# A change to a kernel

A Trainium2 kernel in raw Bass. Each change is traced through the code before it is run; then its result is given, and at the end why.

## The inputs

From the reference program:

~~~python
D_MODEL = 1024
BATCH = 1
SEQ = 512
DEPTH = 1
MEM_LEN = 256
ATTN_HEADS = 16
ATTN_KV_HEADS = 4
HEAD_DIM = 64
WINDOW = 128
BLOCK = 128
SSD_EXPAND = 2
D_INNER = SSD_EXPAND * D_MODEL
SSD_HEAD_DIM = 64
SSD_HEADS = D_INNER // SSD_HEAD_DIM
SSD_GROUPS = 8
D_STATE = 128
CONV_K = 5
CHUNK = 128
X_HEADS = 4
X_HEAD_DIM = 128
D_FF = 4 * D_MODEL
EPS = 1e-6
Q_W = ATTN_HEADS * HEAD_DIM
KV_W = ATTN_KV_HEADS * HEAD_DIM
BC_W = SSD_GROUPS * D_STATE
XBC_W = D_INNER + 2 * BC_W
DT_W = 2 * SSD_HEADS
GATE_W = 2 * D_MODEL
OFF_K = Q_W
OFF_V = OFF_K + KV_W
OFF_Z = OFF_V + KV_W
OFF_XBC = OFF_Z + D_INNER
OFF_DT = OFF_XBC + XBC_W
OFF_GATE = OFF_DT + DT_W
D_IN_PROJ = OFF_GATE + GATE_W
CHUNK_2 = 64
ROPE_THETA = 10000.0
A_HEADS = 8
A_DK = 64
A_DV = 64
CONV_K_2 = 4
B_HEADS = 8
B_KV_HEADS = 2
B_HD = 64
IDX_HEADS = 8
IDX_HD = 64
TOPK_MAX = 256
N_GROUPS = 4
EXPERTS_PER_GROUP = 4
N_EXPERTS = N_GROUPS * EXPERTS_PER_GROUP
TOPK_IN_GROUP = 2
D_EXPERT = 256
A_QK_W = A_HEADS * A_DK
def setup_inputs(seed=0):
    out = dict(first_inputs(seed))
    for name, value in second_inputs(seed + 1).items():
        if name != "x":
            out[name + "_2"] = value
    return out
def setup_inputs(seed=0):
    import zlib
    import numpy as np
    out = dict(_drawn_inputs(seed))
    spreads = {}
    factors = {'attn_sink': 7.432,
     'conv_b': 2.708,
     'd_skip': 3.666,
     'norm_cross': 5.583,
     'norm_mem': 5.48,
     'b_gate_2': 5.098,
     'a_norm_g_2': 3.445,
     'b_router_group_2': 27.217,
     'b_router_expert_2': 12.046,
     'final_norm_g_2': 8.0,
     'norm_ffn': 3.907,
     'norm2_g_2': 3.138}
    for name, (base, spread) in spreads.items():
        noise = np.random.default_rng([zlib.crc32(name.encode()), seed]).standard_normal(out[name].shape)
        drawn = base * np.exp(spread * noise) if base else spread * noise
        out[name] = jnp.asarray(drawn.astype(out[name].dtype))
    for name, factor in factors.items():
        out[name] = (out[name] * factor).astype(out[name].dtype)
    return out
~~~

## The kernel

This version passes the check below. Parts that the changes do not touch are left out, as marked.

~~~python
from contextlib import ExitStack
import numpy as np
import concourse.bass as bass
from concourse import mybir
ALU = mybir.AluOpType
ACT = mybir.ActivationFunctionType
F32 = mybir.dt.float32
I32 = mybir.dt.int32
F32R = mybir.dt.float32r
AX = mybir.AxisListType
P = 128
T = 512
NT = T // P
D = 1024
DC = D // P
BANK = 512
EPS = 1e-6
WIDE = 256
NEG = -1e30
MEM = 256
HEADS, KV_HEADS, HD = 16, 4, 64
D_INNER, SSD_HEADS, GROUPS, D_STATE, TAPS = 2048, 32, 8, 128, 5
GH = SSD_HEADS // GROUPS
GW = D_INNER // GROUPS
X_HEADS, XD = 4, 128
D_FF = 4096
OFF_K = HEADS * HD
OFF_V = OFF_K + KV_HEADS * HD
OFF_Z = OFF_V + KV_HEADS * HD
OFF_XBC = OFF_Z + D_INNER
OFF_DT = OFF_XBC + D_INNER + 2 * GROUPS * D_STATE
OFF_GATE = OFF_DT + 2 * SSD_HEADS
AH, AD, TAPS_2 = 8, 64, 4
BH, BKV = 8, 2
# ... lines 35 to 47 left out
    def __init__(self, tensor):
        self.hi, self.lo = tensor[:, 0], tensor[:, 1]
    def shaped(self, chunks, n):
        part = Pair.__new__(Pair)
        part.hi, part.lo = (t.rearrange("p a b -> p (a b)")[:, 0:chunks * n].rearrange("p (a b) -> p a b", a=chunks)
                            for t in (self.hi, self.lo))
        return part
class Core:
    def __init__(self, nc, ctx):
        self.nc, self.ctx = nc, ctx
        self.ps = ctx.enter_context(nc.psum_tensor("ps", [P, 8, BANK], F32))
        self.ring = ctx.enter_context(nc.sbuf_tensor("ring", [P, 2, 4096], F32))
# ... lines 60 to 62 left out
        self.top = 0
# ... lines 64 to 66 left out
        self.hi_made = self.semaphore("weights_hi_made")
        self.split = self.semaphore("weights_split")
        self.pair_hi = self.semaphore("activation_hi_made")
        self.pair_made = self.semaphore("activation_split")
        self.unit_ready = self.semaphore("product_ready")
        self.unit_stored = {e: self.semaphore(f"product_stored_{e}") for e in ("act", "dve")}
        self.followed = self.semaphore("product_followed")
        self.slots = self.units = self.chunks = self.follows = 0
        self.stored = {"act": 0, "dve": 0}
        self.fence = {e: self.semaphore(f"stage_done_{e}") for e in ("pe", "act", "dve", "pool")}
    def semaphore(self, name):
        return self.ctx.enter_context(self.nc.semaphore(name))
    def take_pair(self, chunks, n):
        size = 2 * chunks * n
        self.top = -(-self.top // 8) * 8
        assert self.top + size <= self.arena_size, (self.top, size)
        t = self.nc.alloc_sbuf_tensor_at(f"pair_{self.pairs}", [P, 2, chunks, n], F32R,
                                         offset=self.arena_at + 4 * self.top)
# ... lines 85 to 90 stand in the diff
        v = self.arena[:, self.top:self.top + n]
        self.top += n
        if len(shape) == 2:
            v = v.rearrange("p (a b) -> p a b", a=shape[0])
        elif len(shape) == 3:
            v = v.rearrange("p (a b c) -> p a b c", a=shape[0], b=shape[1])
        elif len(shape) == 4:
            v = v.rearrange("p (a b c d) -> p a b c d", a=shape[0], b=shape[1], c=shape[2])
        return v
    def finish(self, eng, name):
        eng.drain().then_inc(self.fence[name], 1)
    def begin(self, eng, stage):
        if stage:
            for other in self.fence.values():
                eng.wait_ge(other, stage)
def product(nc, out, lhs, rhs, start, stop):
    nc.tensor.matmul(out, lhs[1], rhs[0], start=start, stop=False)
    nc.tensor.matmul(out, lhs[0], rhs[1], start=False, stop=False)
# ... lines 109 to 127 stand in the diff
        chunks = follows = 0
        self.slot0, self.unit0, self.stored0 = core.slots, core.units, dict(core.stored)
        if start:
            core.chunks += start[2]
        self.chunk0, self.follow0, self.landed0 = core.chunks, core.follows, list(core.raw_count)
        for j in jobs:
            for i in range(j.slots):
                first = len(self.units)
                step = dict(j=j, i=i, first=first, needs=dict(count) if j.needs and i == 0 else None,
# ... lines 137 to 145 left out
        self.count, self.chunks, self.follows = count, chunks, follows
# ... lines 147 to 152 left out
        core.chunks += repeat * chunks
        core.follows += repeat * follows
# ... lines 155 to 160 stand in the diff
        with eng.Fori(0, self.repeat) as r:
# ... lines 162 to 166 left out
    def sync(self, sp):
        core = self.core
        if self.slot0:
            sp.wait_ge(core.split, self.slot0)
        if self.repeat == 1:
            for k in range(self.n):
                if k == self.RAW and self.params:
                    self.params(sp)
                self.load(sp, k, 0)
            if self.n <= self.RAW and self.params:
                self.params(sp)
        else:
            self.rounds(sp, lambda r: [self.load(sp, k, r) for k in range(self.n)])
# ... lines 180 to 192 left out
    def split_hi(self, act, k, r):
        core, n = self.core, self.width(k)
        par = k % self.RAW
        act.wait_ge(core.landed[par], self.landed0[par] + 16 * (k // self.RAW + 1) + 16 // self.RAW * self.n * r)
        act.activation(self.pair.hi[:, k % 2, 0:n], self.raw(k)[:, 0:n], ACT.Copy).then_inc(core.hi_made, 1)
    def split_lo(self, dve, k, r):
        core, n = self.core, self.width(k)
# ... lines 200 to 228 left out
    def source_lo(self, dve, k, r):
        if k < self.n and self.plan[k]["source"]:
            step = self.plan[k]
# ... lines 232 to 236 left out
    def multiply(self, pe, k, r):
        core, nc = self.core, self.core.nc
        step = self.plan[k]
        j, first = step["j"], step["first"]
        pe.wait_ge(core.split, self.slot0 + k + 1 + r * self.n)
        self.wait_needs(pe, step, r)
        w = [t[:, k % 2, 0:j.kc * j.cols].rearrange("p (k n) -> p k n", k=j.kc) for t in (self.pair.hi, self.pair.lo)]
        a = (j.act.hi, j.act.lo)
        for u in range(j.per_slot):
            m = first + u
            bank = m % self.BANKS
            if m >= self.BANKS or self.repeat > 1:
# ... lines 249 to 252 left out
                pe.wait_ge(core.unit_stored[e], self.stored0[e] + c + r * self.count[e])
                if f > 0:
                    pe.wait_ge(core.followed, self.follow0 + f + r * self.follows)
                else:
                    assert not self.units[m - self.BANKS][2] or m < self.BANKS and self.repeat == 1
# ... lines 258 to 263 stand in the diff
                    mm = product(nc, core.ps[0:width, bank, 0:j.nt], [x[:, c, u * P:u * P + width] for x in w],
                                 [x[:, c, 0:j.nt] for x in a], **flags)
# ... lines 266 to 277 stand in the diff
                    e, c, _ = self.units[m - j.per_slot]
                    eng.wait_ge(core.unit_stored[e], self.stored0[e] + c + r * self.count[e])
                j.store(eng, i, u, core.ps[:, m % self.BANKS, :], r).then_inc(core.unit_stored[name], 1)
            elif j.follow:
                eng.wait_ge(core.unit_stored["act"], self.stored0["act"] + self.units[m][1] + r * self.count["act"])
                j.follow(eng, i, u, r).then_inc(core.followed, 1)
        if k + 2 < self.n or self.repeat > 1:
            if name == "act":
                eng.wait_ge(core.unit_ready, self.unit0 + first + j.per_slot + r * len(self.units))
# ... lines 287 to 289 left out
        if k + 1 < self.n and self.plan[k + 1]["source"]:
            if name == "act":
                eng.wait_ge(core.unit_ready, self.unit0 + first + j.per_slot + r * len(self.units))
# ... lines 293 to 295 left out
    def scalar(self, act):
        self.split_hi(act, 0, 0)
        assert not (self.plan[0]["source"] and self.repeat > 1)
        self.start_hi(act)
# ... lines 300 to 305 stand in the diff
        self.start_lo(dve)
# ... lines 307 to 316 stand in the diff
def columns_of(w, kc, width, base=0, row0=0):
    view = w.rearrange("(k p) n -> p k n", p=P)
    return lambda i, r: view[:, row0:row0 + kc, base + i * width:base + (i + 1) * width]
def feature_norm(core, stage, src, gain, dst, nt=T):
    nc, ps = core.nc, core.ps
    mark = core.top
    sq = core.take(DC, nt)
    v, r, a = core.take(nt), core.take(nt), core.take(nt)
    core.top = mark
    squares, summed, var_ready, root_ready = core.norm_sems
    k = core.norms
    core.norms += 1
    def scalar(act):
        for c in range(DC):
            act.activation(sq[:, c, :], src[:, c, :], ACT.Square).then_inc(squares, 1)
        act.wait_ge(var_ready, k + 1)
        act.activation(r, v, ACT.Sqrt).then_inc(root_ready, 1)
    def tensor(pe):
        for c in range(DC):
            pe.wait_ge(squares, DC * k + c + 1)
            mm = nc.tensor.matmul(ps[:, 4, 0:nt], core.ones, sq[:, c, :], start=c == 0, stop=c == DC - 1)
        mm.then_inc(summed, 1)
    def vector(dve):
        dve.wait_ge(summed, k + 1)
        dve.tensor_scalar(v, ps[:, 4, 0:nt], 1.0 / D, EPS, ALU.mult, ALU.add).then_inc(var_ready, 1)
        dve.wait_ge(root_ready, k + 1)
        newton_rsqrt(core, dve, v, r, a)
        for c in range(DC):
# ... lines 345 to 350 stand in the diff
    dve.tensor_tensor(a, r, r, ALU.mult)
    dve.drain()
    dve.tensor_tensor(a, a, v, ALU.mult)
    dve.drain()
    dve.tensor_scalar(a, a, -0.5, 1.5, ALU.mult, ALU.add)
    dve.drain()
    dve.tensor_tensor(r, r, a, ALU.mult)
    dve.drain()
def mixer_kernel(nc, IN, out, debug):
    with ExitStack() as ctx:
        core = Core(nc, ctx)
        ps = core.ps
# ... lines 363 to 368 stand in the diff
        PROWS = 3
        rows = core.take(PROWS, P)
        cols = core.take(PROWS * P)
        col = {}
        pieces, at = [], 0
        for name, n in (("norm_mix", 8), ("norm_cross", 8), ("norm_mem", 8), ("norm_ffn", 8), ("norm_final", 8),
# ... lines 375 to 381 left out
            done = 0
            while done < n:
                m = min(n - done, P - at % P)
                pieces.append((rows[at % P:at % P + m, at // P, :], flat[done:done + m, :]))
                done, at = done + m, at + m
        assert at <= PROWS * P
        x_at = core.top
        xT = core.take(DC, T)
        hT = core.take(DC, T)
# ... lines 391 to 398 left out
        def stage_load():
# ... lines 400 to 419 left out
            def vector(dve):
                dve.memset(rows, 0.0).then_inc(s_prow, 1)
                for c in range(DC // 2):
                    dve.wait_ge(s_turned, c + 1)
                    dve.tensor_copy(xT[:, c, :], ps[:, c, :]).then_inc(s_copied, 1)
                dve.wait_ge(s_turned, DC + 1)
                dve.tensor_copy(cols, ps[:, 0, 0:PROWS * P]).then_inc(s_made, 1)
            def scalar(act):
                for c in range(DC // 2, DC):
                    act.wait_ge(s_turned, c + 1)
                    act.activation(xT[:, c, :], ps[:, c, :], ACT.Copy)
            def tensor(pe):
# ... lines 432 to 437 left out
                pe.wait_ge(s_small, 16 * len(pieces))
# ... lines 439 to 443 left out
        s_turned_to = sem("activations_turned")
        turns = [0]
        def turn(src, dst, chunks, nt=T):
            base = turns[0]
            turns[0] += chunks
            def tensor(pe):
                for c in range(chunks):
                    for t in range(nt // P):
                        mm = nc.tensor.transpose(ps[:, c, t * P:(t + 1) * P], src[:, t, c * P:(c + 1) * P], core.ident)
                    mm.then_inc(s_turned_to, 1)
            def vector(dve):
                for c in range(chunks):
# ... lines 456 to 474 stand in the diff
            return lambda eng, i, u, acc, r: eng.tensor_tensor(dst[:, i * per_slot + u, :], acc,
                                                               dst[:, i * per_slot + u, :], ALU.add)
        def gate_store(dst, bias=None):
            def store(eng, i, u, acc, r):
                m = i * 2 + u
                return eng.activation(dst[:, m, :], acc, ACT.Sigmoid, bias=0.0 if bias is None else bias[:, m:m + 1])
            return store
        def times_store(dst, gate, per_slot=2):
# ... lines 483 to 486 left out
        def add_times_store(dst, gate, scratch, per_slot=2, wait=None):
            def store(eng, i, u, acc, r):
                m = i * per_slot + u
                if wait:
                    eng.wait_ge(*wait)
                eng.tensor_tensor(scratch[:, u % 2, :], acc, gate[:, m, :], ALU.mult)
                eng.drain()
                return eng.tensor_tensor(dst[:, m, :], dst[:, m, :], scratch[:, u % 2, :], ALU.add)
            return store
        def broadcast(src, n):
# ... lines 497 to 502 stand in the diff
            kd = core.take(KV_HEADS, T)
            v = core.take(NT, KV_HEADS * HD)
            W = 3 * P
            dist = core.take(W)
            dist2 = core.take(W)
            sink = core.take(HEADS)
            above = core.top
            attn = core.take(NT, D)
# ... lines 511 to 516 stand in the diff
                for half in range(2):
                    for copy in range(2):
                        ins = eng.activation(kd[64 * copy:64 * copy + 64, 2 * u + half, :],
                                             acc[64 * half:64 * half + 64, :], ACT.Copy)
                return ins
# ... lines 522 to 536 stand in the diff
             out_stored) = mix_sems
            first_sp = first["sp"]
            def sync(sp):
                sp.dma_start(sink, broadcast(IN["attn_sink"], HEADS)).then_inc(s_sink, 16)
                first_sp(sp)
            first["sp"] = sync
            def pool(gp):
# ... lines 544 to 550 left out
                                 pattern=[[-1, W]], channel_multiplier=1)
# ... lines 552 to 643 stand in the diff
                dve.tensor_scalar(a, x, -1.0, None, ALU.mult)
# ... lines 645 to 666 left out
            def scalar(act):
                act.wait_ge(r0, base + 1)
                act.activation(u, u, ACT.Exp).then_inc(r1, 1)
            return vector, scalar
        ssdT = None
        def stages_ssd():
            mark = core.top
# ... lines 674 to 676 left out
            H = SSD_HEADS
# ... lines 678 to 681 left out
            whole = core.take(2, NT, H)
            bias, alog = core.take(2, H), core.take(2, H)
# ... lines 684 to 689 left out
            s_par, sp0, sp1, s_a, s_exp, s_a_ready, s_sums = (
# ... lines 691 to 701 stand in the diff
            def sync(sp):
                core.begin(sp, before)
# ... lines 704 to 711 stand in the diff
                for c in range(NT):
# ... lines 713 to 722 left out
                                                       in1=alog[:, d, :], op0=ALU.mult, op1=ALU.mult)
# ... lines 724 to 732 stand in the diff
                soft_a(act)
                act.wait_ge(s_sums, 1)
                flat = lambda t: t.rearrange("p d c h -> p (d c h)")
# ... lines 736 to 744 stand in the diff
                for bank, masks in ((0, (LE, GE)), (1, (core.ones, core.ones)), (2, (GT, LT))):
# ... lines 746 to 1119 left out
            def ssd_pool(gp):
                with gp.Fori(0, GROUPS) as g:
                    def steps(n):
# ... lines 1123 to 1145 left out
                    ins.then_inc(diag_done, 1)
# ... lines 1147 to 1175 stand in the diff
            memT = core.take(DC, MEM)
# ... lines 1177 to 1180 left out
            pr, pt = core.take(3, MEM), core.take(2, MEM)
            U = X_HEADS * NT
            shift, total, den = (core.take(U) for _ in range(3))
            above = core.top
            mt = core.take(MT, D)
            s_mem, normed = sem("memory_landed"), sem("cross_probs_normed")
            (scores_ready, scores_read, shift_ready, probs_ready, probs_turned, turned_copied, out_ready,
             out_stored) = mix_sems
            U0 = HEADS * NT
            before = len(stages)
# ... lines 1191 to 1284 left out
        ROUNDS = 4
# ... lines 1286 to 1359 left out
            def scalar(act):
                act.wait_ge(pads, 1)
                first_act(act)
            first["act"] = scalar
            first_dve = first["dve"]
            def vector(dve):
                dve.memset(up[:, :, 0:PAD], 0.0).then_inc(pads, 1)
                first_dve(dve)
# ... lines 1368 to 1877 left out
            def vector(dve):
                first_dve(dve)
                angle_vector(dve)
# ... lines 1881 to 2074 left out
        def stages_moe():
# ... lines 2076 to 2247 left out
            yield Project(core, weights, [j for e in range(PER) for j in expert(e)] +
                               [down(IN["w_exp_down_2"][0].rearrange("e f n -> (e f) n"), expT)],
                               repeat=ROUNDS, start=(hP, hT, DC)).programs()
        def stages_store():
            mark = core.top
# ... lines 2253 to 2256 left out
            def tensor(pe):
                for c in range(DC):
                    for t in range(NT):
                        mm = nc.tensor.transpose(ps[:, c, t * P:(t + 1) * P], hT[:, c, t * P:(t + 1) * P], core.ident)
                    mm.then_inc(f_turned, 1)
            def vector(dve):
                for c in range(0, DC, 2):
                    dve.wait_ge(f_turned, c + 1)
                    dve.tensor_copy(final[:, :, c * P:(c + 1) * P], ps[:, c, :].rearrange("p (t n) -> p t n", t=NT))
            def scalar(act):
                for c in range(1, DC, 2):
                    act.wait_ge(f_turned, c + 1)
                    act.activation(final[:, :, c * P:(c + 1) * P], ps[:, c, :].rearrange("p (t n) -> p t n", t=NT),
                                   ACT.Copy)
            yield dict(pe=tensor, dve=vector, act=scalar)
            before = len(stages)
# ... lines 2273 to 2277 left out
            yield dict(sp=sync)
# ... lines 2279 to 2299 stand in the diff
        for st in stages_ssd():
            run(st)
        core.top = mark2 = core.top - DC * T
# ... lines 2303 to 2312 left out
        core.top = mark2
        for st in stages_moe():
            run(st)
        core.top = mark2
# ... lines 2317 to 2359 left out
    arrays, IN = {}, {}
# ... lines 2361 to 2363 left out
        IN[name] = nc.dram_tensor(f"in_{name}", a.shape, mybir.dt.from_np(a.dtype), kind="ExternalInput").ap()
# ... lines 2365 to 2372 left out
~~~

## The check

Each version is built for the chip and then run in the instruction-level simulator with its race detector on. The run must end, and the outputs must be finite and agree with the reference within bounds. A version can fail by a data race, a semaphore race, a deadlock, NaN or inf, wrong values, a read of memory that it has not written, or a refusal by the build. The simulator fills memory that was never written with NaN and refuses most reads of bytes that still belong to an earlier tile.

## Change 1, to the kernel above

~~~diff
--- before.py
+++ after.py
@@ -85,6 +85,11 @@
         self.pairs += 1
         self.top += size
         return Pair(t)
+    def pair_at(self, at, chunks, n):
+        top, self.top = self.top, at
+        pair = self.take_pair(chunks, n)
+        self.top = top
+        return pair
     def take(self, *shape):
         n = int(np.prod(shape))
         assert self.top + n <= self.arena_size, (self.top, n)
@@ -109,19 +114,28 @@
     return nc.tensor.matmul(out, lhs[0], rhs[0], start=False, stop=stop)
 class Job:
     def __init__(self, kind, weights, act, kc, cols, slots, store, on="act", nt=T, needs=False, source=None,
-                 follow=None, with_last=False):
+                 follow=None, with_last=False, fresh=None):
         self.kind, self.weights, self.act, self.kc, self.cols = kind, weights, act, kc, cols
         self.slots, self.store, self.on, self.nt, self.needs = slots, store, on, nt, needs
-        self.source, self.follow, self.with_last = source, follow, with_last
+        self.source, self.follow, self.with_last, self.fresh = source, follow, with_last, fresh
         self.per_slot = -(-cols // P) if kind == "features" else nt // P
         assert kc * cols <= Project.SLOT
         assert not follow or on == "act"
+class Beside:
+    def __init__(self, steps, **engines):
+        self.steps, self.engines = steps, engines
+        self.done = dict.fromkeys(engines, 0)
+    def upto(self, name, eng, n):
+        while name in self.engines and self.done[name] < min(n, self.steps):
+            self.engines[name](eng, self.done[name])
+            self.done[name] += 1
 class Project:
     BANKS = 4
     SLOT = 2048
     RAW = 4
-    def __init__(self, core, weights, jobs, repeat=1, start=None, params=None):
+    def __init__(self, core, weights, jobs, repeat=1, start=None, params=None, lead=None, beside=None):
         self.core, self.repeat, self.pair, self.start = core, repeat, weights, start
+        self.lead, self.beside = lead or {}, beside
         self.plan, self.units = [], []
         self.params = params
         count = {"act": 0, "dve": 0}
@@ -155,6 +169,15 @@
         for e in count:
             core.stored[e] += repeat * count[e]
         assert repeat == 1 or (self.n % self.RAW == 0 and len(self.units) % self.BANKS == 0)
+        assert not beside or repeat == 1
+        self.pieces = sum(p["j"].per_slot * p["j"].kc for p in self.plan)
+    def steps_by(self, pieces):
+        return -(-self.beside.steps * pieces // self.pieces)
+    def aside(self, name, eng, pieces):
+        if self.beside:
+            self.beside.upto(name, eng, self.steps_by(pieces))
+    def pieces_before(self, k, u):
+        return sum(p["j"].per_slot * p["j"].kc for p in self.plan[:k]) + u * self.plan[k]["j"].kc
     def rounds(self, eng, body):
         if self.repeat == 1:
             return body(0)
@@ -258,6 +281,8 @@
             for c in range(j.kc):
                 if step["source"] and u == 0:
                     pe.wait_ge(core.pair_made, self.chunk0 + step["chunks"] + c + 1 + r * self.chunks)
+                if j.fresh and step["i"] == 0 and u == 0:
+                    pe.wait_ge(core.pair_made, j.fresh + c + 1)
                 flags = dict(start=c == 0, stop=c == j.kc - 1)
                 if j.kind == "features":
                     width = min(P, j.cols - u * P)
@@ -266,12 +291,15 @@
                 else:
                     mm = product(nc, core.ps[:, bank, 0:j.cols], [x[:, c, u * P:(u + 1) * P] for x in a],
                                  [x[:, c, :] for x in w], **flags)
-            mm.then_inc(core.unit_ready, 1)
+                if c == j.kc - 1:
+                    mm.then_inc(core.unit_ready, 1)
+                self.aside("pe", pe, self.pieces_before(k, u) + c + 1)
     def put(self, eng, name, k, r):
         core, step = self.core, self.plan[k]
         j, i, first = step["j"], step["i"], step["first"]
         for u in range(j.per_slot):
             m = first + u
+            self.aside(name, eng, self.pieces_before(k, u + 1))
             if j.on == name:
                 eng.wait_ge(core.unit_ready, self.unit0 + m + 1 + r * len(self.units))
                 if j.with_last:
@@ -300,6 +328,8 @@
         self.source_hi(act, 0, 0)
         if self.n > 1:
             self.split_hi(act, 1, 0)
+        if "act" in self.lead:
+            self.lead["act"](act)
         self.rounds(act, lambda r: [self.put(act, "act", k, r) for k in range(self.n)])
     def vector(self, dve):
         self.split_lo(dve, 0, 0)
@@ -307,10 +337,14 @@
         self.source_lo(dve, 0, 0)
         if self.n > 1:
             self.split_lo(dve, 1, 0)
+        if "dve" in self.lead:
+            self.lead["dve"](dve)
         self.rounds(dve, lambda r: [self.put(dve, "dve", k, r) for k in range(self.n)])
     def tensor(self, pe):
         if self.start:
             pe.wait_ge(self.core.pair_made, self.chunk0)
+        if "pe" in self.lead:
+            self.lead["pe"](pe)
         self.rounds(pe, lambda r: [self.multiply(pe, k, r) for k in range(self.n)])
     def programs(self):
         return dict(sp=self.sync, pe=self.tensor, act=self.scalar, dve=self.vector)
@@ -345,6 +379,45 @@
             dve.scalar_tensor_tensor(out=dst[:, c, :], in0=src[:, c, :], scalar=gain[:, c:c + 1], in1=r,
                                      op0=ALU.mult, op1=ALU.mult)
     return dict(act=scalar, pe=tensor, dve=vector)
+def norm_pair(core, src, gain, whole, pair, may_write):
+    nc, ps, nt = core.nc, core.ps, T
+    sq = core.take(DC, nt)
+    v, r, a = core.take(nt), core.take(nt), core.take(nt)
+    squares, summed, var_ready, root_ready = core.norm_sems
+    k = core.norms
+    core.norms += 1
+    chunk0 = core.chunks
+    core.chunks += DC
+    scaled0 = core.scaled_count
+    core.scaled_count += DC
+    def scalar(act):
+        for c in range(DC):
+            act.activation(sq[:, c, :], src[:, c, :], ACT.Square).then_inc(squares, 1)
+        act.wait_ge(var_ready, k + 1)
+        act.activation(r, v, ACT.Sqrt).then_inc(root_ready, 1)
+        act.wait_ge(*may_write)
+        for c in range(DC):
+            act.wait_ge(core.scaled, scaled0 + c + 1)
+            act.activation(pair.hi[:, c, :], whole[:, c, :], ACT.Copy).then_inc(core.pair_hi, 1)
+    def tensor(pe):
+        for c in range(DC):
+            pe.wait_ge(squares, DC * k + c + 1)
+            mm = nc.tensor.matmul(ps[:, 4, 0:nt], core.ones, sq[:, c, :], start=c == 0, stop=c == DC - 1)
+        mm.then_inc(summed, 1)
+    def vector(dve):
+        dve.wait_ge(summed, k + 1)
+        dve.tensor_scalar(v, ps[:, 4, 0:nt], 1.0 / D, EPS, ALU.mult, ALU.add).then_inc(var_ready, 1)
+        dve.wait_ge(root_ready, k + 1)
+        newton_rsqrt(core, dve, v, r, a)
+        for c in range(DC + 1):
+            if c < DC:
+                dve.scalar_tensor_tensor(out=whole[:, c, :], in0=src[:, c, :], scalar=gain[:, c:c + 1], in1=r,
+                                         op0=ALU.mult, op1=ALU.mult).then_inc(core.scaled, 1)
+            if c:
+                dve.wait_ge(core.pair_hi, chunk0 + c)
+                dve.tensor_tensor(pair.lo[:, c - 1, :], whole[:, c - 1, :], pair.hi[:, c - 1, :].bitcast(F32),
+                                  ALU.subtract).then_inc(core.pair_made, 1)
+    return dict(act=scalar, pe=tensor, dve=vector), chunk0
 def newton_rsqrt(core, dve, v, r, a):
     dve.reciprocal(r, r)
     dve.drain()
@@ -363,6 +436,7 @@
         sem = core.semaphore
         core.norm_sems = [core.semaphore(n) for n in ("squares_ready", "squares_summed", "variance_ready", "root_ready")]
         core.norms = 0
+        core.scaled, core.scaled_count = core.semaphore("norm_scaled"), 0
         core.ident = core.take(P)
         core.ones = core.take(P)
         LE, GT, LT, GE = (core.take(P) for _ in range(4))
@@ -456,19 +530,21 @@
                     dve.wait_ge(s_turned_to, base + c + 1)
                     dve.tensor_copy(dst[:, c, :], ps[:, c, 0:nt])
             return dict(pe=tensor, dve=vector)
-        def project(jobs, params=None):
+        def project(jobs, params=None, lead=None, beside=None):
             mark = core.top
-            n = max(j.source.shape[1] * j.source.shape[2] for j in jobs)
-            act, weights = core.take_pair(1, n), core.take_pair(2, Project.SLOT)
+            n = max([j.source.shape[1] * j.source.shape[2] for j in jobs if j.source is not None] or [0])
+            act, weights = n and core.take_pair(1, n), core.take_pair(2, Project.SLOT)
             core.top = mark
             last = None
             for j in jobs:
+                if j.act:
+                    continue
                 same = j.source is last
                 last = j.source
                 j.act = act.shaped(j.kc, j.nt)
                 if same:
                     j.source = None
-            return Project(core, weights, jobs, params=params).programs()
+            return Project(core, weights, jobs, params=params, lead=lead, beside=beside).programs()
         def copy_store(dst, scale=1.0, per_slot=2):
             return lambda eng, i, u, acc, r: eng.activation(dst[:, i * per_slot + u, :], acc, ACT.Copy, scale=scale)
         def add_store(dst, per_slot=2):
@@ -497,6 +573,10 @@
             return bass.AP(src.tensor, src.offset, [[0, P], [1, n]])
         mix_sems = [sem(f"attention_{n}") for n in ("scores_ready", "scores_read", "shift_ready", "probs_ready",
                                                     "probs_turned", "turned_copied", "mix_ready", "mix_stored")]
+        x_parked = nc.dram_tensor("x_parked", (P, DC, T), F32, kind="Internal").ap()
+        gate_parked = nc.dram_tensor("gate_parked", (P, DC, T), F32, kind="Internal").ap()
+        s_x_parked, s_gate_parked = sem("x_stream_parked"), sem("gate_parked")
+        hP1 = core.pair_at(x_at, DC, T)
         def stage_attention():
             mark = core.top
             qT = core.take(DC, T)
@@ -511,6 +591,9 @@
             s, pr, pt = core.take(3, W), core.take(3, W), core.take(2, W)
             U = HEADS * NT
             top, shift, total, esink, den = (core.take(U) for _ in range(5))
+            gate = core.take(DC, T)
+            staged = core.take(2, T)
+            beside_at = core.top
             core.top = above
             w = IN["w_in"][0]
             def k_store(eng, i, u, acc, r):
@@ -522,15 +605,18 @@
             def dt_store(eng, i, u, acc, r):
                 n = 2 * SSD_HEADS
                 return eng.activation(dt_raw[:, u * n:(u + 1) * n], acc[:, 0:n], ACT.Copy)
-            jobs = [Job("features", columns_of(w, DC, 256), None, DC, 256, 4, copy_store(qT, HD ** -0.5),
-                             source=hT),
-                    Job("features", columns_of(w, DC, 256, OFF_K), None, DC, 256, 1, k_store, source=hT),
-                    Job("tokens", columns_of(w, DC, 256, OFF_V), None, DC, 256, 1,
-                             lambda eng, i, u, acc, r: eng.activation(v[:, u, :], acc[:, 0:256], ACT.Copy),
-                             source=hT),
-                    Job("tokens", columns_of(w, DC, WIDE, OFF_DT), None, DC, WIDE, 1, dt_store,
-                        source=hT)]
-            first = project(jobs)
+            lead, fresh = norm_pair(core, xT, col["norm_mix"], hT, hP1, (s_x_parked, 16))
+            jobs = [Job("features", columns_of(w, DC, 256), hP1, DC, 256, 4, copy_store(qT, HD ** -0.5),
+                        fresh=fresh),
+                    Job("features", columns_of(w, DC, 256, OFF_K), hP1, DC, 256, 1, k_store),
+                    Job("tokens", columns_of(w, DC, 256, OFF_V), hP1, DC, 256, 1,
+                             lambda eng, i, u, acc, r: eng.activation(v[:, u, :], acc[:, 0:256], ACT.Copy)),
+                    Job("tokens", columns_of(w, DC, WIDE, OFF_DT), hP1, DC, WIDE, 1, dt_store)]
+            before = len(stages)
+            def park_x(sp):
+                core.begin(sp, before)
+                sp.dma_start(x_parked, xT).then_inc(s_x_parked, 16)
+            first = project(jobs, params=park_x, lead=lead)
             core.top = mark
             s_sink, s_dist, sum_ready = sem("sink_landed"), sem("distances_made"), sem("sums_ready")
             (scores_ready, scores_read, shift_ready, probs_ready, probs_turned, turned_copied, out_ready,
@@ -552,92 +638,109 @@
                 gp.drain().then_inc(s_dist, 1)
             first["pool"] = pool
             units = [(h, b, max(0, b - 1), min(NT, b + 2)) for h in range(HEADS) for b in range(NT)]
-            def tensor(pe):
-                for u in range(U + 3):
-                    if u < U:
-                        h, b, k0, k1 = units[u]
-                        r = 64 * (h % 2)
-                        if u >= 3:
-                            pe.wait_ge(scores_read, u - 2)
-                        nc.tensor.matmul(ps[:, u % 3, 0:(k1 - k0) * P], qT[r:r + 64, h // 2, b * P:(b + 1) * P],
-                                         kd[r:r + 64, h // 4, k0 * P:k1 * P], start=True, stop=True)\
-                            .then_inc(scores_ready, 1)
-                    if 2 <= u <= U + 1:
-                        n = u - 2
-                        h, b, k0, k1 = units[n]
-                        pe.wait_ge(probs_ready, n + 1)
-                        if n >= 2:
-                            pe.wait_ge(turned_copied, n - 1)
-                        for k in range(k1 - k0):
-                            mm = nc.tensor.transpose(ps[:, 3 + n % 2, k * P:(k + 1) * P],
-                                                     pr[:, n % 3, k * P:(k + 1) * P], core.ident)
-                        mm.then_inc(probs_turned, 1)
+            def tensor(pe, u):
+                if u < U:
+                    h, b, k0, k1 = units[u]
+                    r = 64 * (h % 2)
+                    if u >= 2:
+                        pe.wait_ge(scores_read, u - 1)
+                    nc.tensor.matmul(ps[:, 4 + u % 2, 0:(k1 - k0) * P], qT[r:r + 64, h // 2, b * P:(b + 1) * P],
+                                     kd[r:r + 64, h // 4, k0 * P:k1 * P], start=True, stop=True)\
+                        .then_inc(scores_ready, 1)
+                if 2 <= u <= U + 1:
+                    n = u - 2
+                    h, b, k0, k1 = units[n]
+                    pe.wait_ge(probs_ready, n + 1)
+                    if n >= 1:
+                        pe.wait_ge(turned_copied, n)
+                    for k in range(k1 - k0):
+                        mm = nc.tensor.transpose(ps[:, 6, k * P:(k + 1) * P], pr[:, n % 3, k * P:(k + 1) * P],
+                                                 core.ident)
+                    mm.then_inc(probs_turned, 1)
+                if u >= 3:
+                    n = u - 3
+                    h, b, k0, k1 = units[n]
+                    pe.wait_ge(turned_copied, n + 1)
+                    if n >= 2:
+                        pe.wait_ge(out_stored, n - 1)
+                    for k in range(k1 - k0):
+                        mm = nc.tensor.matmul(ps[:, 7, n % 2 * HD:(n % 2 + 1) * HD], pt[:, n % 2, k * P:(k + 1) * P],
+                                              v[:, k0 + k, (h // 4) * HD:(h // 4 + 1) * HD],
+                                              start=k == 0, stop=k == k1 - k0 - 1)
+                    mm.then_inc(out_ready, 1)
+            def vector(dve, u):
+                if u == 0:
+                    dve.wait_ge(s_dist, 1)
+                    dve.tensor_tensor(dist, dist, dist2, ALU.max)
+                    dve.drain()
+                    dve.wait_ge(s_sink, 16)
+                if u < U:
+                    h, b, k0, k1 = units[u]
+                    n = (k1 - k0) * P
+                    w0 = (k0 - b + 1) * P
+                    dve.wait_ge(scores_ready, u + 1)
                     if u >= 3:
-                        n = u - 3
-                        h, b, k0, k1 = units[n]
-                        pe.wait_ge(turned_copied, n + 1)
-                        if n >= 2:
-                            pe.wait_ge(out_stored, n - 1)
-                        for k in range(k1 - k0):
-                            mm = nc.tensor.matmul(ps[:, 5 + n % 2, 0:HD], pt[:, n % 2, k * P:(k + 1) * P],
-                                                  v[:, k0 + k, (h // 4) * HD:(h // 4 + 1) * HD],
-                                                  start=k == 0, stop=k == k1 - k0 - 1)
-                        mm.then_inc(out_ready, 1)
-            def vector(dve):
-                dve.wait_ge(s_dist, 1)
-                dve.tensor_tensor(dist, dist, dist2, ALU.max)
-                dve.drain()
-                dve.wait_ge(s_sink, 16)
-                for u in range(U + 3):
-                    if u < U:
-                        h, b, k0, k1 = units[u]
-                        n = (k1 - k0) * P
-                        w0 = (k0 - b + 1) * P
-                        dve.wait_ge(scores_ready, u + 1)
-                        if u >= 3:
-                            dve.wait_ge(probs_ready, u - 2)
-                        dve.scalar_tensor_tensor(out=s[:, u % 3, 0:n], in0=dist[:, w0:w0 + n],
-                                                 scalar=-(2.0 ** (-8.0 * (h + 1) / HEADS)),
-                                                 in1=ps[:, u % 3, 0:n], op0=ALU.mult, op1=ALU.add)\
-                            .then_inc(scores_read, 1)
-                        dve.drain()
-                        dve.tensor_reduce(top[:, u:u + 1], s[:, u % 3, 0:n], AX.X, ALU.max)
-                        dve.drain()
-                        dve.tensor_scalar(shift[:, u:u + 1], top[:, u:u + 1], sink[:, h:h + 1], -1.0,
-                                          ALU.max, ALU.mult).then_inc(shift_ready, 1)
+                        dve.wait_ge(probs_ready, u - 2)
+                    dve.scalar_tensor_tensor(out=s[:, u % 3, 0:n], in0=dist[:, w0:w0 + n],
+                                             scalar=-(2.0 ** (-8.0 * (h + 1) / HEADS)),
+                                             in1=ps[:, 4 + u % 2, 0:n], op0=ALU.mult, op1=ALU.add)\
+                        .then_inc(scores_read, 1)
+                    dve.drain()
+                    dve.tensor_reduce(top[:, u:u + 1], s[:, u % 3, 0:n], AX.X, ALU.max)
+                    dve.drain()
+                    dve.tensor_scalar(shift[:, u:u + 1], top[:, u:u + 1], sink[:, h:h + 1], -1.0,
+                                      ALU.max, ALU.mult).then_inc(shift_ready, 1)
+                if u >= 3:
+                    n = u - 3
+                    h, b = units[n][:2]
+                    dve.wait_ge(sum_ready, n + 1)
+                    dve.tensor_tensor(den[:, n:n + 1], total[:, n:n + 1], esink[:, n:n + 1], ALU.add)
+                    dve.drain()
+                    dve.reciprocal(den[:, n:n + 1], den[:, n:n + 1])
+                    dve.drain()
+                    dve.wait_ge(out_ready, n + 1)
+                    dve.tensor_scalar(attn[:, b, h * HD:(h + 1) * HD], ps[:, 7, n % 2 * HD:(n % 2 + 1) * HD],
+                                      den[:, n:n + 1], None, ALU.mult).then_inc(out_stored, 1)
+            def scalar(act, u):
+                if u == 0:
+                    act.wait_ge(s_sink, 16)
+                if u < U:
+                    h, b, k0, k1 = units[u]
+                    n = (k1 - k0) * P
+                    act.wait_ge(shift_ready, u + 1)
                     if u >= 3:
-                        n = u - 3
-                        h, b = units[n][:2]
-                        dve.wait_ge(sum_ready, n + 1)
-                        dve.tensor_tensor(den[:, n:n + 1], total[:, n:n + 1], esink[:, n:n + 1], ALU.add)
-                        dve.drain()
-                        dve.reciprocal(den[:, n:n + 1], den[:, n:n + 1])
-                        dve.drain()
-                        dve.wait_ge(out_ready, n + 1)
-                        dve.tensor_scalar(attn[:, b, h * HD:(h + 1) * HD], ps[:, 5 + n % 2, 0:HD],
-                                          den[:, n:n + 1], None, ALU.mult).then_inc(out_stored, 1)
-            def scalar(act):
-                act.wait_ge(s_sink, 16)
-                for u in range(U + 2):
-                    if u < U:
-                        h, b, k0, k1 = units[u]
-                        n = (k1 - k0) * P
-                        act.wait_ge(shift_ready, u + 1)
-                        if u >= 3:
-                            act.wait_ge(probs_turned, u - 2)
-                        act.activation(pr[:, u % 3, 0:n], s[:, u % 3, 0:n], ACT.Exp, bias=shift[:, u:u + 1],
-                                       accum_out=total[:, u:u + 1]).then_inc(probs_ready, 1)
-                        act.activation(esink[:, u:u + 1], sink[:, h:h + 1], ACT.Exp, bias=shift[:, u:u + 1])\
-                            .then_inc(sum_ready, 1)
-                    if u >= 2:
-                        n = u - 2
-                        h, b, k0, k1 = units[n]
-                        act.wait_ge(probs_turned, n + 1)
-                        if n >= 2:
-                            act.wait_ge(out_ready, n - 1)
-                        act.activation(pt[:, n % 2, 0:(k1 - k0) * P], ps[:, 3 + n % 2, 0:(k1 - k0) * P], ACT.Copy)\
-                            .then_inc(turned_copied, 1)
-            return first, dict(pe=tensor, dve=vector, act=scalar), attn
+                        act.wait_ge(probs_turned, u - 2)
+                    act.activation(pr[:, u % 3, 0:n], s[:, u % 3, 0:n], ACT.Exp, bias=shift[:, u:u + 1],
+                                   accum_out=total[:, u:u + 1]).then_inc(probs_ready, 1)
+                    act.activation(esink[:, u:u + 1], sink[:, h:h + 1], ACT.Exp, bias=shift[:, u:u + 1])\
+                        .then_inc(sum_ready, 1)
+                if 2 <= u <= U + 1:
+                    n = u - 2
+                    h, b, k0, k1 = units[n]
+                    act.wait_ge(probs_turned, n + 1)
+                    if n >= 2:
+                        act.wait_ge(out_ready, n - 1)
+                    act.activation(pt[:, n % 2, 0:(k1 - k0) * P], ps[:, 6, 0:(k1 - k0) * P], ACT.Copy)\
+                        .then_inc(turned_copied, 1)
+            def park_store(eng, i, u, acc, r):
+                m = 2 * i + u
+                if m >= 2:
+                    eng.wait_ge(s_gate_parked, 16 * (m - 1))
+                return eng.activation(staged[:, m % 2, :], acc, ACT.Sigmoid)
+            core.top = beside_at
+            gates = project([
+                Job("features", columns_of(w, DC, 256, OFF_GATE + D), hP1, DC, 256, 4, park_store),
+                Job("features", columns_of(w, DC, 256, OFF_GATE), hP1, DC, 256, 4, gate_store(gate))],
+                beside=Beside(U + 3, pe=tensor, dve=vector, act=scalar))
+            core.top = mark
+            gates_sp, act0 = gates["sp"], core.stored["act"] - 16
+            def store_gates(sp):
+                gates_sp(sp)
+                for m in range(8):
+                    sp.wait_ge(core.unit_stored["act"], act0 + m + 1)
+                    sp.dma_start(gate_parked[:, m, :], staged[:, m % 2, :]).then_inc(s_gate_parked, 16)
+            gates["sp"] = store_gates
+            return first, gates, attn, gate
         def softplus(x, u, a, b, ready, base, act_too):
             r0, r1 = ready
             def vector(dve):
@@ -691,11 +794,10 @@
                 sem(n) for n in ("ssd_parameters_landed", "softplus_arg", "softplus_exp", "a_log_exp", "decay_exp",
                                  "log_decays_ready", "decay_sums_ready"))
             before = len(stages)
-            parked = nc.dram_tensor("parked", (2, P, DC, T), F32, kind="Internal").ap()
-            s_parked, s_unparked, s_h_hi = sem("streams_parked"), sem("streams_back"), sem("ssd_input_hi_made")
+            parked = nc.dram_tensor("parked", (P, DC, T), F32, kind="Internal").ap()
+            s_parked, s_unparked = sem("streams_parked"), sem("streams_back")
             here = core.top
-            core.top = x_at
-            hP = core.take_pair(DC, T)
+            hP = hP1
             core.top = merged_at
             wP = core.take_pair(2, DC * P)
             core.top = here
@@ -704,8 +806,7 @@
                 sp.dma_start(bias.rearrange("p d h -> p (d h)"), broadcast(IN["dt_bias"], 2 * H)).then_inc(s_par, 16)
                 sp.dma_start(alog.rearrange("p d h -> p (d h)"), broadcast(IN["a_log"], 2 * H)).then_inc(s_par, 16)
                 sp.dma_start(dskip, broadcast(IN["d_skip"], H)).then_inc(s_par, 16)
-                sp.dma_start(parked[0], xT).then_inc(s_parked, 16)
-                sp.dma_start(parked[1], merged).then_inc(s_parked, 16)
+                sp.dma_start(parked, merged).then_inc(s_parked, 16)
             soft_v, soft_a = softplus(raw, u_, a_, b_, (sp0, sp1), 0, None)
             def decay_vector(dve):
                 dve.wait_ge(s_par, 48)
@@ -724,9 +825,6 @@
                 ins.then_inc(s_a_ready, 1)
                 dve.wait_ge(s_exp, 1)
                 dve.tensor_tensor(wst, wst, dt, ALU.mult)
-                for c in range(DC):
-                    dve.wait_ge(s_h_hi, c + 1)
-                    dve.tensor_tensor(hP.lo[:, c, :], hT[:, c, :], hP.hi[:, c, :].bitcast(F32), ALU.subtract)
             def decay_scalar(act):
                 act.wait_ge(s_par, 48)
                 act.activation(alog, alog, ACT.Exp).then_inc(s_a, 1)
@@ -736,9 +834,7 @@
                 act.activation(flat(into), ps[:, 0, 0:2 * NT * H], ACT.Exp)
                 act.activation(flat(whole), ps[:, 1, 0:2 * NT * H], ACT.Exp)
                 act.activation(flat(wst), ps[:, 2, 0:2 * NT * H], ACT.Exp).then_inc(s_exp, 1)
-                act.wait_ge(s_parked, 32)
-                for c in range(DC):
-                    act.activation(hP.hi[:, c, :], hT[:, c, :], ACT.Copy).then_inc(s_h_hi, 1)
+                act.wait_ge(s_parked, 16)
             def decay_tensor(pe):
                 pe.wait_ge(s_a_ready, 1)
                 n = NT * H
@@ -1147,29 +1243,25 @@
                     for n in range(4, 8):
                         steps(n)
             ssd = dict(sp=ssd_sync, pe=ssd_tensor, act=ssd_scalar, dve=ssd_vector, pool=ssd_pool)
-            def whole_again(dve):
-                for c in range(DC):
-                    dve.tensor_tensor(hT[:, c, :], hP.hi[:, c, :].bitcast(F32), hP.lo[:, c, :].bitcast(F32), ALU.add)
             def unpark(sp):
-                core.begin(sp, before + 3)
-                sp.dma_start(merged, parked[1]).then_inc(s_unparked, 16)
-                sp.dma_start(xT, parked[0]).then_inc(s_unparked, 16)
+                core.begin(sp, before + 2)
+                sp.dma_start(gate, gate_parked).then_inc(s_unparked, 16)
+                sp.dma_start(merged, parked).then_inc(s_unparked, 16)
+                sp.dma_start(xT, x_parked).then_inc(s_unparked, 16)
             gate = core.arena[:, inner:inner + DC * T].rearrange("p (a b) -> p a b", a=DC)
             core.top = inner + DC * T
             scratch = core.take(2, T)
             w_branch = IN["w_ssd_branch"][0]
             join = project(
-                [Job("features", columns_of(w, DC, 256, OFF_GATE + D), None, DC, 256, 4, gate_store(gate),
-                          source=hT)] +
                 [Job("features", columns_of(w_branch, DC, 256, row0=c), None, DC, 256, 4,
-                     add_times_store(merged, gate, scratch, wait=(s_unparked, 32)), on="dve",
+                     add_times_store(merged, gate, scratch, wait=(s_unparked, 48)), on="dve",
                      source=ssdT[:, c:c + DC, :])
                  for c in (0, DC)] +
                 [Job("features", columns_of(IN["w_out"][0], DC, 256), None, DC, 256, 4, add_store(xT),
                           on="dve", source=merged, needs=True)],
                 params=unpark)
             core.top = mark
-            return dict(sp=sync, pe=decay_tensor, act=decay_scalar, dve=decay_vector), ssd, dict(dve=whole_again), join
+            return dict(sp=sync, pe=decay_tensor, act=decay_scalar, dve=decay_vector), ssd, join
         def stages_cross():
             mark = core.top
             MT = MEM // P
@@ -2279,21 +2371,16 @@
         stages = []
         run = stages.append
         run(stage_load())
-        run(feature_norm(core, 1, xT, col["norm_mix"], hT))
         dt_raw = core.take(NT * 2 * SSD_HEADS)
         merged_at = core.top
         merged = core.take(DC, T)
         mark2 = core.top
-        proj_qkv, attention, attn = stage_attention()
+        proj_qkv, attention, attn, gate = stage_attention()
         run(proj_qkv)
         run(attention)
-        mark = core.top
         attnT = core.take(DC, T)
-        gate = core.take(DC, T)
         run(turn(attn, attnT, DC))
-        w1 = IN["w_in"][0]
         run(project([
-            Job("features", columns_of(w1, DC, 256, OFF_GATE), None, DC, 256, 4, gate_store(gate), source=hT),
             Job("features", columns_of(IN["w_attn_branch"][0], DC, 256), None, DC, 256, 4,
                      times_store(merged, gate), on="dve", source=attnT)]))
         core.top = mark2
~~~

### Trace

1. The diff, hunk by hunk.
   - `pair_at` makes a `Pair` at a fixed arena offset.
   - `Job` gains `fresh`. `Beside` and `Project` (`lead`, `beside`, `steps_by`, `aside`, `pieces_before`) spread foreign steps over the engines.
   - `multiply` waits on `pair_made` for `fresh`, and calls `aside` after each contraction piece.
   - `put` calls `aside` before each unit. `lead` runs before the rounds.
   - `norm_pair` uses `sq`, `v`, `r`, `a`, bank 4, `norm_sems`, `core.scaled`, `pair_hi` and `pair_made`.
   - `project` accepts jobs that already have `act`.
   - DRAM `x_parked` and `gate_parked` appear with two semaphores, and `hP1` lies at `x_at`.
   - The attention stage becomes per-step functions on banks 4 to 7. A `gates` project on banks 0 to 3 runs beside it, with `park_store`, `staged` and `store_gates`.
   - The SSD stages drop the second split of `hT`. `join` reloads `gate`, `merged` and `xT`.
   - The main sequence drops `feature_norm` and the gate job beside the attention branch.

2. Does `hP1` overwrite a live input? It covers two blocks of 8 x 512 words: `hi` over `xT`, `lo` over `hT`, given that `x_at` needs no rounding. `act.wait_ge(*may_write)` holds the `hi` writes until `xT` is in DRAM. `act.wait_ge(core.scaled, scaled0 + c + 1)` holds chunk c until VectorE has read `src[:, c, :]`. `lo[c-1]` replaces `whole[c-1]` in place after `dve.wait_ge(core.pair_hi, chunk0 + c)`, so ScalarE has already read that chunk. Those lines cover the overlay.

3. Can `park_x` be blocked? For `first`, `params` runs before load 4, after loads 0 to 3. It waits only on the stage fences through `core.begin(sp, before)`. ScalarE's lead waits for 16, which this DMA gives. The new job's first unit then waits `j.fresh + c + 1` for each chunk, and later units follow it in the PE stream. No cycle arises.

4. Do the attention steps order themselves?
   - PE step u waits `scores_read` u-1, given by VectorE step u-2; `probs_ready` u-1, given by ScalarE step u-2; and `turned_copied` u-2, given by ScalarE step u-1.
   - ScalarE step u waits `shift_ready` u+1 from VectorE step u, and `probs_turned` u-1 from PE step u.
   - VectorE step u waits `scores_ready` u+1 and `out_ready` u-2, both from PE step u.
   - At u = 0 only the score, shift and exp run. At u = 3 the first output runs. At u = 66, with U = 64, only the last output and its scaling remain.
   - Every wait points to the same step or an earlier one, in the order PE, VectorE, ScalarE.

5. Does the placement in `multiply` and `put` break that order? There are 16 units of 8 pieces, 128 pieces in all, and 67 steps. PE increments `unit_ready` before the aside that closes the unit. ScalarE and VectorE run the steps up to the end of unit m before touching unit m. For unit 2 that is 24 pieces, ceil(67 x 24 / 128) = 13 steps on each. PE's piece 24 also reaches 13, and units 0 to 3 meet no bank reuse. The interleaving itself progresses.

6. Bank 7 now holds two outputs in columns 0-63 and 64-127. PE writes output n after `out_stored` n-1, so only outputs through n-2 are known to be read. VectorE may still be reading output n-1 in the same bank. The Trainium skill's PSUM page says that a TensorE write and a VectorE read on one bank and quadrant at once collide even with disjoint columns. `turned_copied` n+1 does not order them: the shift feeding it precedes the output read in VectorE's step. This is a hazard. Whether a check sees it depends on whether it goes by bank or by bytes. Banks 4 and 5 are closed by `scores_read`, and bank 6 by `turned_copied`.

7. Does `store_gates` interlock with the loads? It begins with `gates_sp(sp)`, which issues all loads of the project, and only then loops over `sp.dma_start(gate_parked...)`. The two jobs have four slots each, so n = 8. The raw ring is 2 x 4096 words with `SLOT = 2048`, so `RAW = 4` places.

8. Follow ScalarE. `scalar` splits slots 0 and 1. `put(0)` stores units 0 and 1, since `if m >= 2` is false there, and then splits slot 2. `put(1)` must store units 2 and 3 before its tail `if k + 2 < self.n` splits slot 3. Unit 2 goes through `park_store` with i = 1, u = 0, m = 2, and executes `eng.wait_ge(s_gate_parked, 16 * (m - 1))`, a wait for 16.

9. Follow the sync queue. Load 4 replaces slot 0, load 5 slot 1, load 6 slot 2: all three get split without the parking. Load 7 replaces slot 3 in place 3. The body of `load` is left out; but four places, and `split_hi` reading `self.raw(k)`, mean that load 7 cannot safely be issued before slot 3 is split. Slot 3 is split only after units 2 and 3 are stored.

10. The circle is then: ScalarE at unit 2 waits for the first parking DMA. The sync queue issues that DMA only after load 7. Load 7 needs the split of slot 3. That split stands behind unit 2 on ScalarE. VectorE's low split of slot 3 needs `hi_made` from the same place. No other printed line increments `s_gate_parked`. Schedule does not matter, as these are program orders within two in-order streams.

11. Could an unguarded `load` avoid it? Then load 7 would overwrite raw place 3 while slot 3 waits to be read, which the passing kernel's longer projects would also meet. A guarded load is the only reading consistent with the ring.

12. The remainder: in the SSD part, `act.wait_ge(s_parked, 16)` matches the single `parked` DMA. `wait=(s_unparked, 48)` matches three DMAs. `before + 2` follows the dropped stage. `gate` in `join` is read back from `gate_parked`, whose final store lies behind the same stall.

13. Ranking: the parking wait stops the second project on every schedule, at 13 of 67 attention steps. The bank 7 overlap can arise a few steps earlier, but counts only if accesses are judged by bank. The certain stall leads, and the forecast is a hang, with a bank conflict as the rival.

Verdict before the run: it deadlocks (chance of passing: 6 in 100).

### Result

The version read memory that it had not written, or went out of bounds.

~~~text
RuntimeError: Attempt to read data for sbuf tensor pair_0_49 (id: 8) accessed memory that's potentially conflicting with
  - arena (line 61, 
~~~

## Why change 1 failed

Another version passed the same check. Against the failing version (the hunks that bear on the fault; 5 others are left out):

~~~diff
--- before.py
+++ after.py
@@ -195,7 +195,11 @@
             for k in range(self.n):
                 if k == self.RAW and self.params:
                     self.params(sp)
+                if self.between_loads:
+                    self.between_loads(sp, k)
                 self.load(sp, k, 0)
+            if self.between_loads:
+                self.between_loads(sp, self.n)
             if self.n <= self.RAW and self.params:
                 self.params(sp)
         else:
@@ -281,7 +285,7 @@
             for c in range(j.kc):
                 if step["source"] and u == 0:
                     pe.wait_ge(core.pair_made, self.chunk0 + step["chunks"] + c + 1 + r * self.chunks)
-                if j.fresh and step["i"] == 0 and u == 0:
+                if j.fresh is not None and step["i"] == 0 and u == 0:
                     pe.wait_ge(core.pair_made, j.fresh + c + 1)
                 flags = dict(start=c == 0, stop=c == j.kc - 1)
                 if j.kind == "features":
@@ -661,8 +666,8 @@
                     n = u - 3
                     h, b, k0, k1 = units[n]
                     pe.wait_ge(turned_copied, n + 1)
-                    if n >= 2:
-                        pe.wait_ge(out_stored, n - 1)
+                    if n >= 1:
+                        pe.wait_ge(out_stored, n)
                     for k in range(k1 - k0):
                         mm = nc.tensor.matmul(ps[:, 7, n % 2 * HD:(n % 2 + 1) * HD], pt[:, n % 2, k * P:(k + 1) * P],
                                               v[:, k0 + k, (h // 4) * HD:(h // 4 + 1) * HD],
@@ -725,21 +730,20 @@
             def park_store(eng, i, u, acc, r):
                 m = 2 * i + u
                 if m >= 2:
-                    eng.wait_ge(s_gate_parked, 16 * (m - 1))
+                    eng.wait_ge(s_gate_parked[m % 2], 16 * (m // 2))
                 return eng.activation(staged[:, m % 2, :], acc, ACT.Sigmoid)
+            act0 = core.stored["act"]
+            def store_gates(sp, k):
+                for m in ((2 * k - 12, 2 * k - 11) if k < 8 else range(4, 8)):
+                    if m >= 0:
+                        sp.wait_ge(core.unit_stored["act"], act0 + m + 1)
+                        sp.dma_start(gate_parked[:, m, :], staged[:, m % 2, :]).then_inc(s_gate_parked[m % 2], 16)
             core.top = beside_at
             gates = project([
                 Job("features", columns_of(w, DC, 256, OFF_GATE + D), hP1, DC, 256, 4, park_store),
                 Job("features", columns_of(w, DC, 256, OFF_GATE), hP1, DC, 256, 4, gate_store(gate))],
-                beside=Beside(U + 3, pe=tensor, dve=vector, act=scalar))
+                beside=Beside(U + 3, pe=tensor, dve=vector, act=scalar), between_loads=store_gates)
             core.top = mark
-            gates_sp, act0 = gates["sp"], core.stored["act"] - 16
-            def store_gates(sp):
-                gates_sp(sp)
-                for m in range(8):
-                    sp.wait_ge(core.unit_stored["act"], act0 + m + 1)
-                    sp.dma_start(gate_parked[:, m, :], staged[:, m % 2, :]).then_inc(s_gate_parked, 16)
-            gates["sp"] = store_gates
             return first, gates, attn, gate
         def softplus(x, u, a, b, ready, base, act_too):
             r0, r1 = ready
@@ -1245,6 +1249,8 @@
             ssd = dict(sp=ssd_sync, pe=ssd_tensor, act=ssd_scalar, dve=ssd_vector, pool=ssd_pool)
             def unpark(sp):
                 core.begin(sp, before + 2)
+                for parked_half in s_gate_parked:
+                    sp.wait_ge(parked_half, 64)
                 sp.dma_start(gate, gate_parked).then_inc(s_unparked, 16)
                 sp.dma_start(merged, parked).then_inc(s_unparked, 16)
                 sp.dma_start(xT, x_parked).then_inc(s_unparked, 16)
~~~

`norm_pair` returns `chunk0 = core.chunks`. `Core` starts `chunks` at 0, and no `Project` has been built before this call, so the q job gets `fresh=0`. In `multiply` the guard is `if j.fresh and step["i"] == 0 and u == 0`. Zero is falsy, so none of the eight `pair_made` waits is emitted, and the new jobs have no `source` to bring the other wait.

TensorE finishes the norm matmuls and finds the weights split, because `split_hi` and `split_lo` precede the lead on their engines. `product` then reads `rhs[0]`, which is `hP1.hi`. Those bytes still hold `xT` in the arena. ScalarE writes `hi` only after `var_ready`, the square root, the Newton steps, `scaled` and `s_x_parked`. `hP1` is the first pair taken in the printed code, so it is very likely `pair_0_49`, although the message is cut off.

The deciding rule comes from the message: a pair may not be read while its bytes belong to the arena. The repair writes `j.fresh is not None`, which emits the waits for 1 to 8. That is a cure. A chip would be harmed: by the code, nothing orders the reads after the writes, so raw `xT` bits would enter the projection.

In the original kernel these jobs had `source=hT`, whose `pair_made` wait did not depend on a truthy start value.

The trace in hindsight. Step 3 is the false one: "The new job's first unit then waits `j.fresh + c + 1` for each chunk". It evaluated the body of the `if` and not its condition, and never put a number to `fresh`. `self.slots = self.units = self.chunks = self.follows = 0` and the call of `norm_pair` ahead of the first project give 0. Step 2 covered only writes over live inputs, so the first read of `hP1` stayed unexamined.

The stall of steps 8 to 10 lies in the later `gates` project, so it could not be met first. It remains plausible but was not run. The passing version interleaves the parking stores with the loads through `between_loads`, so that circle is gone. Step 6's bank 7 overlap was real by the skill's PSUM page, and the passing version waits `out_stored` for n, which closes it.

Step 12 counted the three DMAs behind `wait=(s_unparked, 48)` but did not ask who waits for the last `gate_parked` stores. `unpark` waits only on engine fences; the passing version adds waits for 64 on each semaphore.

To carry over. When a change gates a wait on an optional counter value tested for truth, work out that value at the first call: a base count of 0 drops the wait. Then confirm that the first read of any overlaid buffer still has one.
